# A change to a kernel

A Trainium2 kernel in raw Bass. Each change is traced through the code before it is run; then its result is given, and at the end why.

## The inputs

From the reference program:

~~~python
D_MODEL = 1024
BATCH = 1
SEQ = 512
DEPTH = 2
MEM_LEN = 256
EPS = 1e-6
ATTN_HEADS = 4
ATTN_HEAD_DIM = 64
ATTN_WIDTH = ATTN_HEADS * ATTN_HEAD_DIM
DILATED_PATTERNS = ((128, 1), (512, 4), (2048, 16))
WINDOW_BLOCK = 128
ROPE_THETA = 500000.0
ROPE_DIM = ATTN_HEAD_DIM // 4
CONV_GROUPS = 4
CONV_WIDTH = D_MODEL // 4
CONV_K = 3
GDN_HEADS = 4
GDN_HEAD_DIM = 128
GDN_WIDTH = GDN_HEADS * GDN_HEAD_DIM
GDN_CONV_K = 4
GDN_CHUNK = 64
MIX_WIDTH = ATTN_WIDTH + CONV_WIDTH + GDN_WIDTH
IN_SPLITS = (ATTN_WIDTH, ATTN_WIDTH, ATTN_WIDTH,
             CONV_WIDTH, CONV_WIDTH, CONV_WIDTH,
             GDN_WIDTH, GDN_WIDTH, GDN_WIDTH, GDN_HEADS, GDN_HEADS, GDN_WIDTH)
IN_WIDTH = 3 * ATTN_WIDTH + 3 * CONV_WIDTH + 4 * GDN_WIDTH + 2 * GDN_HEADS
XATTN_HEADS = 4
XATTN_HEAD_DIM = D_MODEL // XATTN_HEADS
XATTN_WIDTH = XATTN_HEADS * XATTN_HEAD_DIM
FFN_HIDDEN = -(-8 * D_MODEL // (3 * 256)) * 256
GRID_W = 64
CTX_LEN = 256
HEAD_DIM = 64
ROPE_THETA_2 = 10000.0
def setup_inputs(seed=0):
    out = dict(first_inputs(seed))
    for name, value in second_inputs(seed + 1).items():
        if name != "x":
            out[name + "_2"] = value
    return out
def setup_inputs(seed=0):
    import zlib
    import numpy as np
    out = dict(_drawn_inputs(seed))
    spreads = {}
    factors = {'gdn_norm': 3.819,
     'norm_xattn_pre': 2.991,
     'norm_xattn_post': 2.98,
     'norm_ffn_pre': 2.729,
     'norm_ffn_post': 3.915,
     'ctx_2': 8.0,
     'c_ctx_2': 3.63,
     'mod_b_2': 8.0,
     'norm_g_2': 8.0,
     'a_q_gain_2': 8.0,
     'a_k_gain_2': 8.0,
     'b_sink_2': 8.0,
     'c_dw_b_2': 60.599,
     'c_ln_g_2': 32.172,
     'c_ln_b_2': 64.0,
     'd_rpb_2': 169.419}
    for name, (base, spread) in spreads.items():
        noise = np.random.default_rng([zlib.crc32(name.encode()), seed]).standard_normal(out[name].shape)
        drawn = base * np.exp(spread * noise) if base else spread * noise
        out[name] = __import__('jax').numpy.asarray(drawn.astype(out[name].dtype))
    for name, factor in factors.items():
        out[name] = (out[name] * factor).astype(out[name].dtype)
    return out
~~~

## The kernel

This version passes the check below. Parts that the changes do not touch are left out, as marked.

~~~python
from contextlib import ExitStack
import numpy as np
import concourse.bass as bass
from concourse import mybir
P = 128
D = 1024
KC = D // P
S = 512
TT = S // P
M = 256
MT = M // P
DEPTH = 2
EPS = 1e-6
AH, AD = 4, 64
# ... lines 15 to 23 left out
CC = 4
CT = 31
NROW = 8
GW = 64
RAW, SPLIT = 3, 3
QG = 2 * P
# ... lines 30 to 93 left out
    def add(self, name, width):
        self.at[name] = (self.n, width)
        self.n += width
# ... lines 97 to 211 left out
def column_mask():
# ... lines 213 to 216 left out
class Book:
# ... lines 218 to 226 left out
    def done(self, name, *key, by=1):
        self.count[name] = self.count.get(name, 0) + by
        self.mark((name, *key), name, self.count[name])
        return self.sem(name), by
    def loaded(self, name, *key):
        return self.done(name, *key, by=16)
    def when(self, *event):
        name, value = self.known.marks[event] if self.known else ("start", 1)
        if name == "bank_free":
            n, use = self.known.jobs[value]
            name, value = f"bank_free{n}", use + 1
        return self.sem(name), value
# ... lines 239 to 253 left out
    def filled(self, *key):
        return self.done("bank_filled", *key)
    def bank(self, eng, banks, *key):
        eng.wait_ge(*self.when("bank_filled", *key))
        return banks[self.known.jobs[key][0] if self.known else 0]
    def freed(self, *key, also=None):
        n = self.known.jobs[key][0] if self.known else 0
        if also:
            self.mark(also, "bank_free", key)
        return self.sem(f"bank_free{n}"), 1
# ... lines 264 to 266 left out
            self.mark(("bank_filled", *key), "w_used", self.tiles)
        return self.sem("w_used"), 1
def build(nc, dram, out, book):
    f32, f32r, i32 = mybir.dt.float32, mybir.dt.float32r, mybir.dt.int32
    ALU, ACT, AX = mybir.AluOpType, mybir.ActivationFunctionType, mybir.AxisListType
    done, loaded, when = book.done, book.loaded, book.when
    pc, cc = param_columns(), const_columns()
    ctx = ExitStack()
# ... lines 275 to 280 left out
    def sb(stack, name, shape, dt=f32):
        return stack.enter_context(nc.sbuf_tensor(name, shape, dt))
    with ctx:
# ... lines 284 to 290 left out
        rstd = sb(ctx, "rstd", [P, S])
# ... lines 292 to 295 left out
        with ExitStack() as a1:
# ... lines 297 to 299 left out
            with ExitStack() as a1n:
                sq = sb(a1n, "sq", [P, 2, S])
                sqacc = sb(a1n, "sqacc", [P, S])
                spread = sb(a1n, "spread", [P, S])
# ... lines 304 to 316 left out
        with ExitStack() as a4:
            sb(a4, "inputs", [P, KC * (S + M) * 2])
            d_bias = sb(a4, "d_bias", [P, 2, 15 * GW])
            col_mask = sb(a4, "col_mask", [P, GW])
# ... lines 321 to 377 left out
        with ExitStack() as u7:
            d_s = sb(u7, "d_s", [P, 6, S + M])
            d_pt = sb(u7, "d_pt", [P, 2, 6, QG])
            with ExitStack() as u6:
# ... lines 382 to 385 left out
                c_g = sb(u6, "c_g", [P, CC, S])
                c_y = sb(u6, "c_y", [P, CC, S])
                with ExitStack() as u6a:
                    c_u = sb(u6a, "c_u", [P, CC, S + CT - 1])
# ... lines 390 to 395 left out
        def C(name, a=0, b=None):
            at, w = cc[name]
            return con[:, at + a:at + (w if b is None else b)]
        def G(name, c):
            return par[:, pc[name][0] + c:pc[name][0] + c + 1]
        def head(ap, h):
            return ap[:, P * h:P * h + P]
        ones, ident = C("ones"), C("ident")
        filled, freed = book.filled, book.freed
        def claim(pe, *key, hold=False):
            return book.claim(pe, banks, *key, hold=hold)
        def bank(eng, *key):
            return book.bank(eng, banks, *key)
# ... lines 409 to 502 left out
        def rms_act(act, key, n, scale=1.0 / D):
# ... lines 504 to 509 left out
        def sum_squares_dve(dve, key, n, after=None):
# ... lines 511 to 540 left out
        def load_sqrt_act(act):
            act.activation(col[:, 15:16], C("eps"), ACT.Sqrt)
        def post_norm_act(act, key, y, after=None, rms=True):
# ... lines 544 to 663 left out
        def attention_dve(dve, key, units, s, before=None, between=None):
# ... lines 665 to 901 left out
        def warm_pe(pe, n, *key):
            b = claim(pe, "warm", *key)
            for _ in range(n):
                mm = pe.matmul(b[:, :], ident, con[:, 0:512], start=True, stop=True)
            mm.then_inc(*freed("warm", *key))
# ... lines 907 to 1058 left out
        def squares_of_act(act, l):
            for i in range(2 * GH):
                w, h = divmod(i, GH)
                act.wait_ge(*when("silu", l, len(GDN) - 1))
                act.activation(square_of(i), g_qkv[:, 3 * h + w, :], ACT.Square).then_inc(*done("l2_sq", l, i))
        def gdn_first_act(act, l):
            b = bank(act, "l2", l)
            act.activation(cols(L2), b[:, 0:NH], ACT.Sqrt, bias=C("eps_q"), scale=float(GD)).then_inc(*done("rms_q", l))
# ... lines 1067 to 1069 left out
            act.activation(cols(EX), cols(EX), ACT.Exp, scale=-1.0).then_inc(*done("exp_z", l))
            act.activation(cols(BE).rearrange("p (n h) -> p n h", h=GH),
                           cols(AB, 2 * NH).rearrange("p (n h) -> p n h", h=2 * GH)[:, :, GH:2 * GH],
                           ACT.Exp, scale=-1.0).then_inc(*done("exp_b", l))
# ... lines 1074 to 1076 left out
            act.activation(cols(EX), cols(EX), ACT.Ln, bias=ones[:, 0:1]).then_inc(*done("ln_z", l))
# ... lines 1078 to 1082 left out
        def gdn_act(act, l):
# ... lines 1084 to 1125 left out
            for n in range(TT):
# ... lines 1127 to 1133 left out
                act.activation(tmp[:, 4 + n, :], b[:, :], ACT.Square).then_inc(*done("o_sq", l, n))
# ... lines 1135 to 1140 left out
        def diag_act(act, l, n):
            if n == 0:
                act.wait_ge(*when("beta_rk2", l))
            else:
                act.wait_ge(*when("bank_filled", "row", l, n - 1, 1))
# ... lines 1146 to 1148 left out
        def out_rms_act(act, l, n):
            act.wait_ge(*when("ms_o", l, n))
            act.activation(cols(L2 + GH * n, GH), cols(L2 + GH * n, GH), ACT.Sqrt).then_inc(*done("rms_o", l, n))
# ... lines 1152 to 1164 left out
        def gdn_rates_dve(dve, l):
# ... lines 1166 to 1174 left out
            dve.reciprocal(cols(BE), cols(BE)).then_inc(*done("beta", l))
        def gdn_decay_dve(dve, l):
# ... lines 1177 to 1179 left out
            dve.tensor_tensor(cols(KD), cols(DC + NH), cols(DC), ALU.subtract).then_inc(*done("kd", l))
        def gdn_dve(dve, l):
            dve.wait_ge(*when("rms_k", l))
            dve.reciprocal(cols(L2 + NH), cols(L2 + NH)).then_inc(*done("rk", l))
# ... lines 1184 to 1195 left out
            def diag(n):
                if n:
                    dve.wait_ge(*when("bank_filled", "row", l, n - 1, 0))
# ... lines 1199 to 1209 left out
            def products(n):
# ... lines 1211 to 1227 left out
                dve.tensor_tensor(xt3, at_mat[:, n, :].rearrange("p (h n) -> p h n", h=GH),
                                  over_heads(C("level0")), ALU.mult).then_inc(*done("level0", l, n))
                level(1, n)
                dve.wait_ge(*when("level0", l, n))
                dve.tensor_tensor(xt3, over_heads(ident), xt3, ALU.subtract).then_inc(*done("xt", l, 0, n))
            def level(s, n):
                if s >= 2:
                    dve.wait_ge(*when("bank_filled", "y", l, s - 1, n))
                dve.tensor_tensor(tmp[:, 4 + n, :].rearrange("p (h n) -> p h n", h=GH),
                                  at_mat[:, n, :].rearrange("p (h n) -> p h n", h=GH),
                                  over_heads(C(f"level{s}")), ALU.mult).then_inc(*done("level", l, s, n))
# ... lines 1239 to 1282 left out
        def out_diag_dve(dve, l, n):
# ... lines 1284 to 1290 left out
            dve.reciprocal(cols(L2 + GH * n, GH), cols(L2 + GH * n, GH)).then_inc(*done("o_inv", l, n))
            dve.wait_ge(*when("o_inv", l, n))
            if n >= 2:
                dve.wait_ge(*when("bank_filled", "o_row", l, n - 2))
# ... lines 1295 to 1314 left out
        def mod_gain_dve(dve, i):
            g = par[:, pc[f"norm_g{i}"][0]:pc[f"norm_g{i}"][0] + KC]
            if i:
                dve.wait_ge(*when("shifted_in", 0, "ctx", KC - 1))
# ... lines 1319 to 1323 left out
        def sums_act(act, key, source):
            for c in range(KC):
# ... lines 1326 to 1328 left out
                act.activation(sq[:, c % 2, :], hT[:, c, :], ACT.Square).then_inc(*done("sq", *key, c))
        def sums_pe(pe, key):
            b = claim(pe, "ssq", *key)
            pe.matmul(b[:, 0:TT], ident, C("zero").broadcast_to([P, TT]), start=True, stop=True)
            for c in range(KC):
                pe.wait_ge(*when("sq", *key, c))
# ... lines 1335 to 1337 left out
                mm.then_inc(*(filled("ssq", *key) if c == KC - 1 else done("sq_summed", *key, c)))
        def ctx_square_act(act):
            act.dma_start(ctx_sq[:, :, :], dram["ctxT"]).then_inc(*loaded("ctx_early"))
        def ctx_squares_act(act):
            act.wait_ge(*when("ctx_early"))
            act.activation(ctx_sq[:, :, :], ctx_sq[:, :, :], ACT.Square).then_inc(*done("ctx_sq"))
# ... lines 1344 to 1352 left out
        def ctx_ssq_pe(pe, i):
# ... lines 1354 to 1357 left out
            mm.then_inc(*filled("ssq", "m2", i, "ctx"))
        def ctx_rms_act(act, i):
            b = bank(act, "ssq", "m2", i, "ctx")
            act.activation(col[:, 8:8 + MT], b[:, 0:MT], ACT.Sqrt, bias=C("eps"), scale=1.0 / D)\
               .then_inc(*freed("ssq", "m2", i, "ctx", also=("rms", "m2", i, "ctx")))
        def ctx_spread_dve(dve, i):
            dve.wait_ge(*when("rms", "m2", i, "ctx"))
            dve.reciprocal(col[:, 10:10 + MT], col[:, 8:8 + MT]).then_inc(*done("rrms", "m2", i, "ctx"))
            dve.wait_ge(*when("rrms", "m2", i, "ctx"))
            for t in range(MT):
                op = dve.tensor_scalar(ctx_spread[:, P * t:P * t + P], ident, col[:, 10 + t:11 + t], None, ALU.mult)
            op.then_inc(*done("spread", "m2", i, "ctx"))
        def ctx_rstd_pe(pe, i):
            pe.wait_ge(*when("spread", "m2", i, "ctx"))
            b = claim(pe, "rstd", "m2", i, "ctx")
            pe.matmul(b[:, :M], ones, ctx_spread[:, :], start=True, stop=True).then_inc(*filled("rstd", "m2", i, "ctx"))
# ... lines 1374 to 1383 left out
        def mod_chunks_dve(dve, i, part, first=0, last=KC):
# ... lines 1385 to 1387 left out
            for c in range(first, last + 1):
                if c < last:
                    if c >= 2:
                        dve.wait_ge(*when("shifted_in", i, p, c - 2))
                    dve.scalar_tensor_tensor(out=t[:, c % 2, sl], in0=stream(p)[:, c, :n],
                                             scalar=mod_gain[:, w, c:c + 1], in1=row[:, :n],
                                             op0=ALU.mult, op1=ALU.mult)\
                       .then_inc(*(freed("rstd", "m2", i, p, also=("scaled", i, p, c)) if c == KC - 1
                                   else done("scaled", i, p, c)))
                if c > first:
                    e = c - 1
                    dve.wait_ge(*when("hi", i, p, e))
                    dve.scalar_tensor_tensor(out=b_lo[:, e, sl], in0=t[:, e % 2, sl],
                                             scalar=mod[:, i, e, w:w + 1], in1=b_hi[:, e, sl].bitcast(f32),
                                             op0=ALU.add, op1=ALU.subtract).then_inc(*done("shifted_in", i, p, e))
# ... lines 1403 to 1417 left out
        def even_in_pe(pe):
            for w, p in enumerate(("lat", "ctx")):
                group_pe(pe, [((0,), both(name)[w]) for name in E_IN[:2]], mod_ready(0, p), last=p == "ctx")
            for i, name in enumerate(E_IN):
                if i >= 2:
                    product(pe, (0,), both(name))
                if 0 <= i - FIRST - 1 < len(NORMED):
                    norm = NORMED[i - FIRST - 1]
                    for p, _, sl, n, _ in PARTS:
                        pe.wait_ge(*when("e_sq", norm, p))
                        b = claim(pe, "e_ssq", norm, p)
                        pe.matmul(b[:, :n], C("head_ones"), e_t[:, (i - FIRST - 1) % 2, sl], start=True, stop=True)\
                          .then_inc(*filled("e_ssq", norm, p))
                if 0 <= i - FIRST < len(TURNS):
# ... lines 1432 to 1436 left out
                    mm.then_inc(*filled("e_vt", values, g))
                for swap in SWAPS_AFTER.get(i, ()):
                    pe.wait_ge(*(when("e_normed", swap, "lat") if swap in NORMED else when("e_in", swap, "lat")))
                    b = claim(pe, "e_swap", swap)
                    pe.matmul(b[:, :], C("rope2"), e_place(swap)[:, LAT], start=True, stop=True)\
                      .then_inc(*filled("e_swap", swap))
        def even_in_act(act):
            for i, name in enumerate(E_IN):
                scale = AD ** -0.5 if name[:2] == "bq" else 1.0
# ... lines 1446 to 1480 left out
        def even_prep_dve(dve):
            dve.tensor_scalar(col[:, 16:17], G("q_gain", 0), AD ** -0.5, None, ALU.mult).then_inc(*done("q_gain8"))
# ... lines 1483 to 1491 left out
        def head_norm_dve(dve, i):
            name = NORMED[i]
            for p, _, sl, n, _ in PARTS:
                dve.wait_ge(*when("e_rms", name, p))
                dve.reciprocal(e_t[:, i % 2, sl], e_t[:, i % 2, sl]).then_inc(*done("e_rrms", name, p))
# ... lines 1497 to 1603 left out
        def odd_squares_act(act):
            for c in range(KC):
# ... lines 1606 to 1608 left out
                if c >= 2:
                    act.wait_ge(*when("sq_added", "m2", 1, "lat", c - 2))
                act.activation(sq[:, c % 2, :], hT[:, c, :], ACT.Square).then_inc(*done("sq", "m2", 1, "lat", c))
# ... lines 1612 to 1614 left out
                act.activation(spread[:, M * (c % 2):M * (c % 2) + M], cT[:, c, :], ACT.Square)\
                   .then_inc(*done("ctx_sq1", c))
        def odd_sum_dve(dve, c):
            square_add_dve(dve, ("m2", 1, "lat"), c)
            dve.wait_ge(*when("ctx_sq1", c))
            x = spread[:, M * (c % 2):M * (c % 2) + M]
# ... lines 1621 to 1626 left out
        def square_add_dve(dve, key, c):
            dve.wait_ge(*when("sq", *key, c))
            if c == 0:
                op = dve.tensor_copy(sqacc[:, :], sq[:, 0, :])
            else:
                dve.wait_ge(*when("sq_added", *key, c - 1))
                op = dve.tensor_tensor(sqacc[:, :], sqacc[:, :], sq[:, c % 2, :], ALU.add)
            op.then_inc(*done("sq_added", *key, c))
        def odd_in_pe(pe):
            group_pe(pe, [((1,), both(name)[0]) for name, *_ in OJ[:2]], mod_ready(1, "lat"))
            for i, (name, _, _, with_ctx) in enumerate(OJ):
# ... lines 1638 to 1644 stand in the diff
                yield from product_steps(pe, (1,), both(name)[:1])
        def odd_gate(i):
            return (c_g if i < CC else d_g)[:, i % CC, :]
        def odd_gate_take_act(act, u):
            i, rest = divmod(u + 2, KC // 2)
            if rest == 0 and 1 <= i <= 2 * CC:
# ... lines 1651 to 1657 stand in the diff
        def odd_gate_split_dve(dve, u):
            i, rest = divmod(u + 1, KC // 2)
            if rest == 0 and 1 <= i <= 2 * CC:
                lo_after(dve, f"{ODD_GATE[i - 1]}/lat", 1)
        def odd_in_act(act):
            for name, _, _, with_ctx in OJ:
                c, kind = int(name[2]), name[:2]
                if kind in LATE:
                    continue
                b = bank(act, f"{name}/lat", 1)
                if kind == "cv":
                    act.activation(c_u[:, c, CT // 2:CT // 2 + S], b[:, :], ACT.Copy)\
                       .then_inc(*freed(f"{name}/lat", 1, also=("c_val", c)))
                elif kind == "cl":
                    act.activation(c_g[:, c, :], b[:, :], ACT.Sigmoid)\
                       .then_inc(*freed(f"{name}/lat", 1, also=("c_glu", c)))
                elif kind == "dq":
                    act.activation(d_q[:, c, :], b[:, :], ACT.Copy, scale=AD ** -0.5)\
                       .then_inc(*freed(f"{name}/lat", 1, also=("dq", c)))
                else:
                    to = d_k if kind == "dk" else d_v
                    act.activation(to[:, c, LAT], b[:, :], ACT.Copy).then_inc(*freed(f"{name}/lat", 1, also=(kind, c, "lat")))
# ... lines 1680 to 1688 stand in the diff
                dve.tensor_tensor(u, u, c_g[:, c, :], ALU.mult).then_inc(*done("c_in", c))
                dve.wait_ge(*when("c_in", c))
                for j in range(CT):
                    if j == 0:
                        op = dve.tensor_scalar(c_y[:, c, :], c_u[:, c, 0:S], G("dw_w", CT * c), G("dw_b", c),
                                               ALU.mult, ALU.add)
                    else:
                        dve.wait_ge(*when("c_tap", c, j - 1))
                        op = dve.scalar_tensor_tensor(out=c_y[:, c, :], in0=c_u[:, c, j:j + S],
                                                      scalar=G("dw_w", CT * c + j), in1=c_y[:, c, :],
# ... lines 1699 to 1704 stand in the diff
                for w, at in ((0, 0), (1, side + S)):
                    dve.memset(c_u[:, c, at:at + side], 0.0).then_inc(*done("c_zero", c, w))
            dve.wait_ge(*when("c_zero", CC - 1, 1))
            taps = conformer_taps_dve(dve)
            for name, _, _, with_ctx in OJ:
                if name[:2] in LATE:
                    continue
                lo_after(dve, f"{name}/lat", 1)
# ... lines 1713 to 1754 stand in the diff
        def odd_turn_pe(pe):
            for kt in range(6):
                pe.wait_ge(*when("dv", CC - 1, "ctx"))
                b = claim(pe, "d_vt", kt)
                for c in range(CC):
                    mm = pe.transpose(b[:, P * c:P * c + P], d_v[:, c, P * kt:P * kt + P], ident)
                mm.then_inc(*filled("d_vt", kt))
        def odd_turn_act(act):
            for kt in range(6):
                b = bank(act, "d_vt", kt)
                act.activation(d_vt[:, kt, :], b[:, :], ACT.Copy).then_inc(*freed("d_vt", kt, also=("d_vt_in", kt)))
        ROWS15, WIDE = 2 * NROW - 1, 127
        def bias_of(h):
# ... lines 1768 to 1775 stand in the diff
                dst = bias_of(h)[GW * half:GW * half + GW, GW:].rearrange("p (r k) -> p r k", k=GW)
                act.dma_start(dst, src).then_inc(*loaded(f"bias_in{h % 4}", h, half))
        def odd_units():
            units = []
            for c in range(CC):
                for t in range(TT):
                    for lane in range(2):
                        h, lo = 2 * c + lane, AD * lane
                        q = d_q[lo:lo + AD, c, P * t:P * t + P]
                        at = GW * (NROW - 1 - 2 * t)
                        units.append({"head": h, "lane": lane, "group": (c, t // 2), "q0": P * t,
# ... lines 1787 to 1795 stand in the diff
                    dve.wait_ge(*when("col_mask"))
                x = bias_of(h)[:, GW:].rearrange("p (r k) -> p r k", k=GW)
                dve.tensor_tensor(x, x, col_mask[:, None, :].broadcast_to([P, ROWS15 - 1, GW]), ALU.add)\
                   .then_inc(*done("bias", h))
                dve.wait_ge(*when("bias", h))
        def odd_take(act, u):
# ... lines 1802 to 1805 left out
            if half and c + 2 < CC:
                act.wait_ge(*when("s_in", "odd", u, 0))
                for lane in range(2):
                    load_bias(act, 2 * c + 4 + lane)
        def odd_out_act(act):
            for i in range(KC + 2):
# ... lines 1812 to 1814 left out
                if i >= 2:
                    c = i - 2
                    act.wait_ge(*when("odd_gated", c))
                    split_act(act, (c_y if c < CC else d_q)[:, c % CC, :], c, ("d_mix",), hi=b_hi)
        def odd_out_dve(dve):
            for c in range(KC):
                dve.wait_ge(*(when("c_silu", c) if c < CC else when("d_out", c - CC, 1)))
                dve.wait_ge(*when("odd_gate", c))
                x = (c_y if c < CC else d_q)[:, c % CC, :]
                dve.tensor_tensor(x, x, odd_gate(c), ALU.mult).then_inc(*done("odd_gated", c))
            for c in range(KC):
                split_dve(dve, (c_y if c < CC else d_q)[:, c % CC, :], c, ("d_mix",), hi=b_hi, lo=b_lo)
        def second_pe(pe):
            warm_pe(pe, 1, "m2", 0)
            sums_pe(pe, ("m2", 0, "lat"))
            warm_pe(pe, 1, "m2_rstd", 0)
            rstd_pe(pe, ("m2", 0, "lat"), S)
            ctx_rstd_pe(pe, 0)
            warm_pe(pe, 1, "even_in")
            even_in_pe(pe)
            warm_pe(pe, 9, "even_att")
# ... lines 1836 to 1838 left out
            warm_pe(pe, 13, "even_out")
            even_out_pe(pe)
            warm_pe(pe, 2, "m2", 1)
            ssq_pe(pe, ("m2", 1, "lat"), S)
            ctx_ssq_pe(pe, 1)
            warm_pe(pe, 1, "m2_rstd", 1)
            rstd_pe(pe, ("m2", 1, "lat"), S)
# ... lines 1846 to 1854 stand in the diff
                         fill=odd_gate_steps(pe), blocks=lambda i: 4)
            warm_pe(pe, 10, "odd_out")
            for c in range(KC):
                product(pe, (1, c), [("d_y", b_hi, b_lo, S)], need=inputs_ready(("d_mix",)) if c == 0 else None)
            ssq_pe(pe, ("final",), S)
            rstd_pe(pe, ("final",), S)
        def second_act(act):
            act.wait_ge(*when("bank_filled", "y", "f_post", DEPTH - 1, KC - 1))
            act.dma_start(cT[:, :, :], dram["ctxT"]).then_inc(*loaded("c_in2"))
            act.dma_start(rope_t[:, :, :], dram["axial"]).then_inc(*loaded("axial"))
            act.dma_start(bmask[:, :], dram["band_mask"]).then_inc(*loaded("bmask"))
            sums_act(act, ("m2", 0, "lat"), lambda c: ("h", "f_post", DEPTH - 1, c))
            rms_act(act, ("m2", 0, "lat"), S)
# ... lines 1868 to 1873 left out
            load_sqrt_act(act)
            odd_squares_act(act)
            rms_act(act, ("m2", 1, "lat"), S)
            ctx_rms_act(act, 1)
            hi_after(act, "e_y/lat", 0, KC - 1)
            mod_high_act(act, 1, PARTS[0])
            mod_high_act(act, 1, PARTS[1], 0, 2)
            for name, *_ in OJ[:2]:
# ... lines 1882 to 1892 stand in the diff
            load_sqrt_act(act)
            for c in range(KC):
                hi_after(act, "d_y", 1, min(c, KC - 1 - SPLIT))
                act.wait_ge(*when("h3", c))
                if c >= 2:
                    act.wait_ge(*when("sq_added", "final", c - 2))
                act.activation(sq[:, c % 2, :], hT[:, c, :], ACT.Square).then_inc(*done("sq", "final", c))
            rms_act(act, ("final",), S)
            for c in range(KC):
                act.wait_ge(*when("out_ready", c))
                act.dma_start(out[:, c, :], hT[:, c, :]).then_inc(*loaded("out", c))
            act.wait_ge(*when("out", KC - 1))
        def second_dve(dve):
            mod_gain_dve(dve, 0)
            dve.wait_ge(*when("c_in2"))
            spread_dve(dve, ("m2", 0, "lat"), S)
# ... lines 1909 to 1917 left out
            spread_dve(dve, ("m2", 1, "lat"), S)
# ... lines 1919 to 1926 left out
            attention_dve(dve, ("odd",), odd_units(), d_s,
                          before=lambda u: bias_dve(dve, u),
# ... lines 1929 to 1940 left out
            b = bank(dve, "rstd", "final")
            for c in range(KC):
                dve.scalar_tensor_tensor(out=hT[:, c, :], in0=hT[:, c, :], scalar=G("final_g", c), in1=b[:, :],
                                         op0=ALU.mult, op1=ALU.mult)\
                   .then_inc(*(freed("rstd", "final", also=("out_ready", c)) if c == KC - 1
# ... lines 1946 to 1955 left out
        def memory_product_pe(pe, l):
# ... lines 1957 to 1964 left out
            for g in range(4):
# ... lines 1966 to 1970 left out
                mm.then_inc(*filled("xvt", l, g))
        def memory_act(act, l):
            act.wait_ge(*when("vn_in", l, TT - 1))
            act.wait_ge(*when("bank_filled", "go", l, TT - 1))
            act.dma_start(m_in[:, :, :], dram["memT"]).then_inc(*loaded("m_in", l))
# ... lines 1976 to 2108 left out
        def modulation_load_act(act, l, c):
            if c >= MOD_RAW:
                act.wait_ge(*when("mod_out", l, c - MOD_RAW))
            act.dma_start(mod_raw[:, c % MOD_RAW, :], dram["mod_tiles"][l, c])\
               .then_inc(*loaded(f"mod_in{c % MOD_RAW}", l, c))
        def modulation_begin_act(act, l):
            act.wait_ge(*when("bank_filled", "up_p", l, FC - 1))
            act.dma_start(mod_cond[:, :, :], dram["cond_rows"].broadcast_to([P, 2, D])).then_inc(*loaded("cond_in", l))
# ... lines 2117 to 2130 left out
        def down_act(act, l):
# ... lines 2132 to 2136 left out
            for what, i in down_order(l):
# ... lines 2138 to 2144 left out
                else:
# ... lines 2146 to 2150 left out
                    act.activation(sq[:, i % 2, :], b[:, :], ACT.Square).then_inc(*done("sq", *key, i))
# ... lines 2152 to 2155 left out
        def down_dve(dve, l):
            first = book.tiles_by["up_p", l, FC - 1]
            key = ("f_post", l)
            for what, i in down_order(l):
# ... lines 2160 to 2165 left out
                else:
                    dve.wait_ge(*when("sq", *key, i))
                    if i == 0:
                        op = dve.tensor_copy(sqacc[:, :], sq[:, 0, :])
                    else:
                        dve.wait_ge(*when("sq_added", *key, i - 1))
                        op = dve.tensor_tensor(sqacc[:, :], sqacc[:, :], sq[:, i % 2, :], ALU.add)
                    op.then_inc(*done("sq_added", *key, i))
        def rope_table_dve(dve):
# ... lines 2175 to 2185 left out
            step(dve.tensor_scalar(ang, r, C("inv_freq"), None, ALU.mult), "ang")
            for w, quarter in ((0, 0.25), (1, 0.0)):
                step(dve.tensor_scalar(n, ang, 1 / two_pi, quarter, ALU.mult, ALU.add), (w, 0))
                step(dve.tensor_scalar(n, n, magic, None, ALU.add), (w, 1))
                step(dve.tensor_scalar(n, n, magic, None, ALU.subtract), (w, 2))
# ... lines 2191 to 2202 left out
        block = ctx.enter_context(nc.Block())
        layers = range(DEPTH)
        @block.tensor
        def _(pe):
            pe.wait_ge(*when("params", 1))
            for l in layers:
                in_product_pe(pe, l)
                gdn_first_pe(pe, l)
                att_prep_pe(pe, l)
                gdn_decay_pe(pe, l)
                attention_pe(pe, ("att", l), att_units(l), s_buf, att_pt,
                             lambda kt, h: [a_vt[:, kt, AD * h:AD * h + AD]],
                             need=[("roped", l, i) for i in range(4)] + [("avt_in", l, 1)],
                             fill=gate_steps(pe, l), blocks=lambda i: 4)
                gdn_pe(pe, l)
                for c in range(KC):
                    product(pe, ("mix_post", l, c), [("y", a_hi, a_lo, S)],
                            need=inputs_ready(("out", l)) if c == 0 else None)
                    if c == 3:
                        ssq_pe(pe, ("mem", l), M)
                    if c == 5:
                        rstd_pe(pe, ("mem", l), M)
                memory_product_pe(pe, l)
                x_product_pe(pe, l)
                attention_pe(pe, ("x", l), x_units(l), x_s, x_tiles,
                             lambda kt, h: [xvt[:, kt, XD * h + P * o:XD * h + P * o + P] for o in range(2)],
                             need=[("xq_in", l, KC - 1), ("xvt_in", l, 3)])
                for c in range(KC):
                    product(pe, ("x_post", l, c), [("y", a_hi, a_lo, S)],
                            need=inputs_ready(("xo", l)) if c == 0 else None)
                warm_pe(pe, 1, "x_post", l)
                ssq_pe(pe, ("x_post", l), S)
                warm_pe(pe, 1, "x_rstd", l)
                rstd_pe(pe, ("x_post", l), S)
                warm_pe(pe, 5, "f", l)
                ffn_pe(pe, l)
                warm_pe(pe, 3, "f_post", l)
                ssq_pe(pe, ("f_post", l), S)
                warm_pe(pe, 1, "f_rstd", l)
# ... lines 2242 to 2247 stand in the diff
            sp.dma_start(par[:, :], dram["params"]).then_inc(*loaded("params", 1))
            load_weights(sp)
        @block.scalar
        def _(act):
            act.dma_start(pos[:, :], dram["positions"].broadcast_to([P, S])).then_inc(*loaded("pos"))
            for c in range(0, KC, 2):
                act.dma_start(hT[:, c:c + 2, :], dram["xT"][:, c:c + 2, :]).then_inc(*loaded(f"h_in{c // 2}"))
            act.wait_ge(*when("params", 1))
            split_hi(act, 1)
            for l in layers:
                for c in range(KC):
                    high_act(act, ("mix", l), f"mix_pre{l}", hT, a_hi, S, h_before(l), c)
                split_hi(act, SPLIT)
                squares_act(act, ("mix", l), lambda c: hT[:, c, :], S)
                for name, _, _ in JOBS[:2]:
                    hi_after(act, name, l)
                rms_act(act, ("mix", l), S)
                hi_after(act, JOBS[2][0], l)
                rstd_act(act, ("mix", l), S)
                if l == 0:
                    rope_table_act(act)
                in_product_act(act, l)
                gdn_first_act(act, l)
                att_prep_act(act, l)
                gdn_decay_act(act, l)
                attention_act(act, ("att", l), att_units(l), s_buf, att_pt, att_take_act(l),
                              between=lambda u: gate_split_act(act, l, u))
                gdn_act(act, l)
                memory_act(act, l)
                memory_norm_act(act, l)
                memory_product_act(act, l)
                attention_act(act, ("x", l), x_units(l), x_s, x_tiles, x_take_act(l))
                post_norm_act(act, ("x_post", l), y_x, after=lambda c: hi_after(act, "y", "x_post", l, c))
                pre_norm_act(act, ("f", l), f"f_pre{l}", hT, a_hi, S, lambda c: ("h", "x_post", l, c),
                             before_rms=[("gate_p", l, 0)])
                hi_after(act, "up_p", l, 0)
                rstd_act(act, ("f", l), S)
                hi_after(act, "up_p", l, 1)
                ffn_act(act, l)
                down_act(act, l)
            second_act(act)
        @block.vector
        def _(dve):
            dve.wait_ge(*when("params", 1))
            split_lo(dve, 1)
            for c in range(KC):
                low_dve(dve, ("mix", 0), "mix_pre0", hT, a_hi, a_lo, S, c)
            split_lo(dve, SPLIT)
            sum_squares_dve(dve, ("mix", 0), S)
            for l in layers:
                for name, _, _ in JOBS[:2]:
                    lo_after(dve, name, l)
                if l == 0:
                    rope_table_dve(dve)
                spread_dve(dve, ("mix", l), S)
                lo_after(dve, JOBS[2][0], l)
                in_product_dve(dve, l)
                gdn_first_dve(dve, l)
                att_prep_dve(dve, l)
                dve.wait_ge(*when("cmask", l))
                attention_dve(dve, ("att", l), att_units(l), s_buf, between=lambda u: gate_take_dve(dve, l, u))
                gdn_dve(dve, l)
                pre_norm_dve(dve, ("mem", l), f"mem{l}", m_in, m_hi, m_lo, M,
                             before_rms=[("y", "mix_post", l, c) for c in range(3)])
                memory_product_dve(dve, l)
                x_product_dve(dve, l)
                attention_dve(dve, ("x", l), x_units(l), x_s)
                for c in range(KC):
                    split_dve(dve, tmp[:, c, :], c, ("xo", l))
                sum_squares_dve(dve, ("x_post", l), S, after=lambda c: lo_after(dve, "y", "x_post", l, c))
                between_layers_dve(dve, ("x_post", l), f"x_post{l}", y_x, ("f", l), f"f_pre{l}")
                lo_after(dve, "gate_p", l, 0)
                spread_dve(dve, ("f", l), S)
                lo_after(dve, "up_p", l, 0)
                ffn_dve(dve, l)
                down_dve(dve, l)
                between_layers_dve(dve, ("f_post", l), f"f_post{l}", tmp,
                                   ("mix", l + 1) if l + 1 < DEPTH else None, f"mix_pre{l + 1}")
            second_dve(dve)
# ... lines 2327 to 2348 left out
def kernel(**inputs):
# ... lines 2350 to 2353 left out
    def program(book):
        nc = bacc.Bacc("TRN2", target_bir_lowering=False, num_devices=1, dynamic_dma_scratch_size=1024)
        dram = {name: nc.dram_tensor(name, a.shape, mybir.dt.from_np(a.dtype), kind="ExternalInput").ap()
# ... lines 2357 to 2366 left out
~~~

## The check

Each version is built for the chip and then run in the instruction-level simulator with its race detector on. The run must end, and the outputs must be finite and agree with the reference within bounds. A version can fail by a data race, a semaphore race, a deadlock, NaN or inf, wrong values, a read of memory that it has not written, or a refusal by the build. The simulator fills memory that was never written with NaN and refuses most reads of bytes that still belong to an earlier tile. The race detector takes semaphore waits and drains, with what follows from them, as order. Queue order serves between TensorE's matmuls and transposes, except in the row-tile case below; on another engine it does not order a compute instruction's write after an earlier compute instruction's read, whatever the distance. It also counts as data races, when nothing orders them, two engines on one PSUM bank and 32-partition quadrant, reads included; two matmuls from different row tiles of one tiling mode into one bank and quadrant; and two Pool instructions in which different Q7 cores both read or both write the same 16 partitions, the cores being counted from each operand's start partition. A wait on an engine's compute instruction covers its earlier compute instructions. Most reads of SBUF or PSUM bytes last written under another tensor's name are refused, padding included.

## Change 1, to the kernel above

~~~diff
--- before.py
+++ after.py
@@ -1638,7 +1638,13 @@
                 if name[:2] not in LATE and i >= 2:
                     product(pe, (1,), both(name) if with_ctx else both(name)[:1],
                             need=mod_ready(1, "ctx") if name == "dk0" else None)
+                if name == MEAN_AFTER:
+                    odd_turn_pe(pe)
+                    conformer_mean_pe(pe)
+                if name == VAR_AFTER:
+                    conformer_var_pe(pe)
         LATE = ("cg", "dg")
+        MEAN_AFTER, VAR_AFTER = "dq0", "dq2"
         ODD_GATE = [f"{kind}{c}" for kind in LATE for c in range(CC)]
         def odd_gate_steps(pe):
             for name in ODD_GATE:
@@ -1651,7 +1657,7 @@
                 name = ODD_GATE[i - 1]
                 b = bank(act, f"{name}/lat", 1)
                 if name[0] == "c":
-                    act.wait_ge(*when("c_in", i - 1))
+                    act.wait_ge(*when(*glu_done(i - 1)))
                 act.activation(odd_gate(i - 1), b[:, :], ACT.Copy)\
                    .then_inc(*freed(f"{name}/lat", 1, also=("odd_gate_raw", i - 1)))
                 hi_after(act, f"{name}/lat", 1)
@@ -1680,9 +1686,36 @@
                     b = bank(act, f"{name}/ctx", 1)
                     act.activation(to[:, c, CTX], b[:, :M], ACT.Copy).then_inc(*freed(f"{name}/ctx", 1, also=(kind, c, "ctx")))
                 hi_after(act, f"{name}/lat", 1)
+                if name == "cl1":
+                    act.wait_ge(*when("bank_filled", "rstd", "m2", 1, "lat"))
+                    for h in range(2):
+                        load_bias(act, h)
+                    act.dma_start(col_mask[:, :], dram["column_mask"]).then_inc(*loaded("col_mask"))
+                if name == MEAN_AFTER:
+                    odd_turn_act(act)
+                    for i in range(CC):
+                        act.wait_ge(*when(*taps_done(i)))
+                    for h in range(2, 4):
+                        load_bias(act, h)
+                    load_sqrt_act(act)
+                    conformer_squares_act(act)
+                if name == VAR_AFTER:
+                    conformer_std_act(act)
+            conformer_silu_act(act)
+        POOL_C = 1
+        ln_flat = d_pt[:, :, :, :].rearrange("p l k q -> p (l k q)")
+        ln_row = ln_flat[:, 5 * S:6 * S]
+        def ln_sq(c):
+            return ln_flat[:, S * (c + 1):S * (c + 2)]
+        def glu_done(c):
+            return ("c_in_pool",) if c == POOL_C else ("c_in", c)
+        def taps_done(c):
+            return ("c_tap_pool", CT - 1) if c == POOL_C else ("c_tap", c, CT - 1)
         def conformer_taps_dve(dve):
             side = CT // 2
             for c in range(CC):
+                if c == POOL_C:
+                    continue
                 dve.wait_ge(*when("c_val", c))
                 dve.wait_ge(*when("c_glu", c))
                 u = c_u[:, c, side:side + S]
@@ -1699,6 +1732,39 @@
                                                       op0=ALU.mult, op1=ALU.add)
                     op.then_inc(*done("c_tap", c, j))
                     yield
+        def conformer_pool(pool):
+            c, side = POOL_C, CT // 2
+            pool.wait_ge(*when("c_zero", CC - 1, 1))
+            pool.wait_ge(*when("shifted_in", 1, "ctx", KC - 1))
+            pool.wait_ge(*when("c_val", c))
+            pool.wait_ge(*when("c_glu", c))
+            u = c_u[:, c, side:side + S]
+            pool.tensor_tensor(u, u, c_g[:, c, :], ALU.mult).then_inc(*done("c_in_pool"))
+            pool.wait_ge(*when("c_in_pool"))
+            for j in range(CT):
+                if j == 0:
+                    op = pool.tensor_scalar(c_y[:, c, :], c_u[:, c, 0:S], G("dw_w", CT * c), G("dw_b", c),
+                                            ALU.mult, ALU.add)
+                else:
+                    pool.wait_ge(*when("c_tap_pool", j - 1))
+                    op = pool.scalar_tensor_tensor(out=c_y[:, c, :], in0=c_u[:, c, j:j + S],
+                                                   scalar=G("dw_w", CT * c + j), in1=c_y[:, c, :],
+                                                   op0=ALU.mult, op1=ALU.add)
+                op.then_inc(*done("c_tap_pool", j))
+            pool.wait_ge(*when("c_tap_pool", CT - 1))
+            for i in range(1, CC):
+                pool.wait_ge(*when(*taps_done(i)))
+                if i == 1:
+                    pool.wait_ge(*when(*taps_done(0)))
+                else:
+                    pool.wait_ge(*when("c_summed", i - 1))
+                pool.tensor_tensor(ln_row, c_y[:, 0, :] if i == 1 else ln_row, c_y[:, i, :], ALU.add)\
+                    .then_inc(*done("c_summed", i))
+            for i in range(1, CC):
+                pool.wait_ge(*when("c_sq", i))
+                if i > 1:
+                    pool.wait_ge(*when("c_sq_summed", i - 1))
+                pool.tensor_tensor(ln_sq(0), ln_sq(0), ln_sq(i), ALU.add).then_inc(*done("c_sq_summed", i))
         def conformer_dve(dve):
             side = CT // 2
             for c in range(CC):
@@ -1713,42 +1779,40 @@
                 if name != "cv0":
                     for _ in range(9 if with_ctx else 6):
                         next(taps, None)
-            for _ in taps:
-                pass
-            b = bank(dve, "c_sum")
-            dve.wait_ge(*when("c_tap", CC - 1, CT - 1))
-            dve.tensor_scalar(sqacc[:, :], b[:, :], 1.0 / (CC * P), None, ALU.mult)\
-               .then_inc(*freed("c_sum", also=("c_mean",)))
-            dve.wait_ge(*when("c_mean"))
-            for c in range(CC):
-                dve.tensor_tensor(c_y[:, c, :], c_y[:, c, :], sqacc[:, :], ALU.subtract).then_inc(*done("c_centred", c))
-            dve.wait_ge(*when("c_std"))
-            dve.reciprocal(spread[:, :], spread[:, :]).then_inc(*done("c_rstd"))
-            dve.wait_ge(*when("c_rstd"))
-            for c in range(CC):
-                dve.wait_ge(*when("c_centred", c))
-                dve.scalar_tensor_tensor(out=c_y[:, c, :], in0=c_y[:, c, :], scalar=G("ln_g", c), in1=spread[:, :],
-                                         op0=ALU.mult, op1=ALU.mult).then_inc(*done("c_scaled", c))
-        def conformer_pe(pe):
+                if name == MEAN_AFTER:
+                    for _ in taps:
+                        pass
+                    b = bank(dve, "c_sum")
+                    for c in range(CC):
+                        op = dve.scalar_tensor_tensor(out=c_y[:, c, :], in0=b[:, :], scalar=-1.0 / (CC * P),
+                                                      in1=c_y[:, c, :], op0=ALU.mult, op1=ALU.add)
+                        op.then_inc(*(freed("c_sum", also=("c_centred", c)) if c == CC - 1
+                                      else done("c_centred", c)))
+                    bias_dve(dve, 0)
+                if name == VAR_AFTER:
+                    dve.wait_ge(*when("c_std"))
+                    dve.reciprocal(ln_row, ln_row).then_inc(*done("c_rstd"))
+                    dve.wait_ge(*when("c_rstd"))
+                    for c in range(CC):
+                        dve.scalar_tensor_tensor(out=c_y[:, c, :], in0=c_y[:, c, :], scalar=G("ln_g", c), in1=ln_row,
+                                                 op0=ALU.mult, op1=ALU.mult).then_inc(*done("c_scaled", c))
+        def conformer_mean_pe(pe):
             b = claim(pe, "c_sum")
-            for c in range(CC):
-                pe.wait_ge(*when("c_tap", c, CT - 1))
-                mm = pe.matmul(b[:, :], ones, c_y[:, c, :], start=c == 0, stop=c == CC - 1)
-            mm.then_inc(*filled("c_sum"))
+            pe.wait_ge(*when("c_summed", CC - 1))
+            pe.matmul(b[:, :], ones, ln_row, start=True, stop=True).then_inc(*filled("c_sum"))
+        def conformer_var_pe(pe):
             b = claim(pe, "c_var")
-            for c in range(CC):
-                pe.wait_ge(*when("c_sq", c))
-                mm = pe.matmul(b[:, :], ones, sq[:, c % 2, :], start=c == 0, stop=c == CC - 1)
-                mm.then_inc(*(filled("c_var") if c == CC - 1 else done("c_sq_used", c)))
-        def conformer_act(act):
+            pe.wait_ge(*when("c_sq_summed", CC - 1))
+            pe.matmul(b[:, :], ones, ln_sq(0), start=True, stop=True).then_inc(*filled("c_var"))
+        def conformer_squares_act(act):
             for c in range(CC):
                 act.wait_ge(*when("c_centred", c))
-                if c >= 2:
-                    act.wait_ge(*when("c_sq_used", c - 2))
-                act.activation(sq[:, c % 2, :], c_y[:, c, :], ACT.Square).then_inc(*done("c_sq", c))
+                act.activation(ln_sq(c), c_y[:, c, :], ACT.Square).then_inc(*done("c_sq", c))
+        def conformer_std_act(act):
             b = bank(act, "c_var")
-            act.activation(spread[:, :], b[:, :], ACT.Sqrt, bias=C("eps"), scale=1.0 / (CC * P))\
+            act.activation(ln_row, b[:, :], ACT.Sqrt, bias=C("eps"), scale=1.0 / (CC * P))\
                .then_inc(*freed("c_var", also=("c_std",)))
+        def conformer_silu_act(act):
             for c in range(CC):
                 act.wait_ge(*when("c_scaled", c))
                 act.activation(c_y[:, c, :], c_y[:, c, :], ACT.Silu, bias=G("ln_b", c)).then_inc(*done("c_silu", c))
@@ -1768,8 +1832,6 @@
             return (d_bias if h % 4 < 2 else d_bias2)[:, h % 2, :]
         def load_bias(act, h):
             rows = dram["rpb_rows"]
-            if h == 0:
-                act.wait_ge(*when("c_silu", CC - 1))
             for half in range(2):
                 src = bass.AP(rows.tensor, (h * ROWS15 + 1 - half) * GW * WIDE + GW - 1,
                               [[WIDE - 1, GW], [GW * WIDE, ROWS15 - 1], [1, GW]])
@@ -1787,9 +1849,11 @@
                                       "parts": [(0, S, [(q, d_k[lo:lo + AD, c, LAT])], bias_of(h)[:, at:at + S]),
                                                 (S, M, [(q, d_k[lo:lo + AD, c, CTX])], None)]})
             return units
+        bias_added = set()
         def bias_dve(dve, u):
-            if u % (2 * TT):
+            if u % (2 * TT) or ("bias", u // TT) in bias_added:
                 return
+            bias_added.add(("bias", u // TT))
             for h in (u // TT, u // TT + 1):
                 dve.wait_ge(*when(f"bias_in{h % 4}", h, 1))
                 if h == 0:
@@ -1846,9 +1910,6 @@
             ctx_rstd_pe(pe, 1)
             warm_pe(pe, 1, "odd_in")
             odd_in_pe(pe)
-            conformer_pe(pe)
-            odd_turn_pe(pe)
-            warm_pe(pe, 8, "odd_att")
             attention_pe(pe, ("odd",), odd_units(), d_s, pair_tiles(d_pt),
                          lambda kt, h: [d_vt[:, kt, AD * h:AD * h + AD]],
                          need=[("d_vt_in", 5), ("dq", CC - 1), ("dk", CC - 1, "ctx")],
@@ -1882,11 +1943,6 @@
                 hi_after(act, f"{name}/lat", 1)
             mod_high_act(act, 1, PARTS[1], 2)
             odd_in_act(act)
-            conformer_act(act)
-            odd_turn_act(act)
-            for h in range(4):
-                load_bias(act, h)
-            act.dma_start(col_mask[:, :], dram["column_mask"]).then_inc(*loaded("col_mask"))
             attention_act(act, ("odd",), odd_units(), d_s, pair_tiles(d_pt), odd_take,
                           between=lambda u: odd_gate_take_act(act, u))
             odd_out_act(act)
@@ -2242,6 +2298,9 @@
                 rstd_pe(pe, ("f_post", l), S)
                 warm_pe(pe, 5 if l + 1 < DEPTH else 3, "mix", l + 1)
             second_pe(pe)
+        @block.gpsimd
+        def _(pool):
+            conformer_pool(pool)
         @block.sync
         def _(sp):
             sp.dma_start(con[:, :], dram["consts"]).then_inc(*loaded("params", 0))
~~~

### Trace

1. Hunks in diff order.
 - `odd_in_pe`: after job `"dq0"`, `odd_turn_pe` and `conformer_mean_pe` run; after `"dq2"`, `conformer_var_pe`. Banks `d_vt`, `c_sum`, `c_var` move earlier.
 - `odd_gate_take_act`: the wait on `c_in` goes through `glu_done`.
 - `odd_in_act`: loads for heads 0 and 1 plus `col_mask` after `"cl1"`; turns, tap waits, heads 2 and 3, and squares after `"dq0"`; std after `"dq2"`; silu at the end. `ln_row` and `ln_sq` are views of `d_pt`.
 - `conformer_taps_dve`: skips c=1. `conformer_pool` is new on Pool, with `c_in_pool`, `c_tap_pool`, `c_summed`, `c_sq_summed`.
 - `conformer_dve`: centring straight from PSUM, early `bias_dve(dve, 0)`, scaling after `"dq2"`.
 - PE and ACT conformer functions: one matmul per statistic, with `sq` and `spread` no longer used there.
 - `load_bias`: the `c_silu` wait goes. `bias_dve`: a set stops the second add.
 - `second_pe`, `second_act`: old calls and warm-up removed. A `gpsimd` block is added.

2. View bounds. `d_pt` is [P, 2, 6, 256], 3072 floats. `ln_row` is 2560:3072. `ln_sq(0)` is 512:1024, `ln_sq(1)` 1024:1536, `ln_sq(3)` 2048:2560. They are disjoint and inside the tensor, and each has a write before any read under the name `d_pt`: Pool writes `ln_row` at i=1, reading `c_y[:, 0, :]` in its place; ACT writes every `ln_sq(c)`. No allocation grows.

3. Pool operands. All are SBUF, fp32, starting at partition 0 over 128 partitions, so each Q7 core reads and writes its own 16. No PSUM operand appears: the mean is read from PSUM by DVE and the variance by ACT. `scalar_tensor_tensor` and `tensor_scalar` with [P, 1] pointers on Pool: the Trainium skill does not say that Pool lacks them. This stays as a small build risk.

4. Pool taps. Are the halo, value and gate of c=1 written? Pool waits `c_zero` of the last channel, which covers the earlier DVE memsets, then `c_val` 1 and `c_glu` 1. The in-place product signals `c_in_pool` and Pool waits for it. Tap 0 writes `c_y[:, 1, :]`; tap 1 waits `c_tap_pool` 0; tap 15 waits 14; tap 30 waits 29. The final wait on tap 30 precedes the sums. The params reach Pool through DVE, which waited for them before the memsets. These close on printed waits.

5. Does ACT overwrite `c_g[:, 1, :]` while Pool reads it? The gate for cg1 has i=2 and waits `glu_done(1)`, which is `("c_in_pool",)`. The other channels keep `c_in`. Closed.

6. DVE taps now run c=0, 2, 3. Does channel 2 begin so early that DVE blocks on a product needing its own later split? With six taps per job, channel 0 ends at the 31st `next`, and the 32nd asks for `c_val` 2 and `c_glu` 2. That falls in the sixth tap group. In a cv/cl order per channel, cl2 is already behind it. The order of `OJ` is left out, so this is an arithmetic fit only. The ctx jobs take 9 each: seven early groups give 42, eight dk/dv groups give 72, and 114 covers the 93 taps left.

7. `odd_turn_pe` waits `when("dv", CC - 1, "ctx")` after dq0. A cycle exists only if dv3 follows dq0 in `OJ`. That list is left out and no printed line gives the order, so no fault rests on it.

8. Sums. i=1 waits Pool's channel and `taps_done(0)`; i=2 waits `("c_tap", 2, 30)` and `c_summed` 1; i=3 waits `("c_tap", 3, 30)` and `c_summed` 2. PE waits `c_summed` 3 and reads `ln_row`. At dq0 DVE drains `taps` before asking for `c_sum`, so PE, Pool and DVE form a chain and not a cycle. ACT takes the six `d_vt` banks before it waits for taps, so the claims of PE are released too.

9. Centring. Does DVE read its own taps without a completion wait now that the `c_tap` wait is gone? `bank_filled` of `c_sum` follows `c_summed` 3, which follows tap 30 of every channel. Pool's reads of `c_y` are behind the same event, so the in-place writes are ordered. in0 is the only PSUM tensor input, and y − sum/512 is the old value. The bank is freed on the fourth instruction; `("c_centred", 3)` is marked on that free and 0..2 on the counter.

10. Variance. ACT squares wait `c_centred` c. Pool's i=1 waits `c_sq` 1, which covers square 0, then i=2 and i=3 wait the previous sum. PE waits `c_sq_summed` 3 and reads `ln_sq(0)`. The sum is complete: 0+1+2+3.

11. ACT std overwrites `ln_row`, earlier read by the `c_sum` matmul. ACT waits `c_var` filled, a later PE instruction, which covers the read. DVE then waits `c_std`, takes the reciprocal in place and waits `c_rstd`. Scaling overwrites `c_y`: `c_std` follows all ACT squares and, through them, all centring writes. The removed per-channel `c_centred` wait is covered.

12. Attention reuses `d_pt`. ACT has waited every `c_scaled` in silu and `c_var` before that, so DVE reads of `ln_row` and PE and Pool reads of `ln_sq` are behind any ACT write. The attention writers are left out.

13. First writes to `d_pt`. Could they hit bytes of an earlier phase still read? Pool waits `shifted_in` 1/ctx/7 before anything; the ACT squares are downstream. What lies under those bytes is left out; the printed wait covers all modulation.

14. Bias loads. The region of `d_bias` may hold `sq`, `sqacc`, `spread`, since `a1n` closes before `a4` opens. The old guard was silu because `sqacc` and `spread` served the conformer; neither does now. Their last readers before odd_in are the m2 sums and `rstd` matmul; ACT waits `("bank_filled", "rstd", "m2", 1, "lat")` and has taken cl1, a later PE job. Heads 2 and 3 wait all taps, which covers a `c_u` overlap. Where `t` and `d_vt` lie is left out; an overlap with `d_vt` is not shown.

15. `bias_dve(dve, 0)` at dq0 waits bias loads issued by ACT at cl1, so no cycle. It adds and waits both `bias` events. At attention u=0 the set holds ("bias", 0) and returns; u=8 is new and runs. The set is created inside `build`, so a second build of the program starts empty. No double add.

16. The dq2 step: ACT takes dq2 then `c_var`; PE issues dq2 then var; DVE does dq2's split then waits `c_std`. ACT's squares were finished at dq0 and Pool needs only them. No cycle. New semaphores are four, against one dropped, `c_sq_used`.

17. Weighing. No printed line gives a fault. The riskiest new access is ACT's `ln_row` write over PE's operand, closed by `bank(act, "c_var")`. The remaining doubt is in the left-out `OJ` order, in the address overlaps under the early loads and turns, and in Pool's `scalar_tensor_tensor`. The forecast is a pass.

Verdict before the run: it passes the check (chance of passing: 77 in 100).

### Result

The version was refused by the build.

~~~text
ValueError: I-14534: Engine Pool is invalid for TensorScalarPtr instruction. Must be DVE. A scalar_tensor_tensor runs only on the Vector engine (DVE), and the compiler refuses the program. Use nc.vector.scalar_tensor_tensor
  line 2418, in program: build(nc, dram, out, book)
  line 2301, in build: @block.gpsimd
  line 2303, in _: conformer_pool(pool)
  line 1750, in conformer_pool: op = pool.scalar_tensor_tensor(out=c_y[:, c, :], in0=c_u[:, c, j:j + S],
~~~

## Trying a fix

Step 3 left Pool's `scalar_tensor_tensor` as a small build risk and did not settle it. The message refuses it: line 1750, in `conformer_pool`, forms `c_u` times the `dw_w` weight plus `c_y`, an instruction that only DVE may run. The change set this off by moving channel 1's taps to Pool. Tap 0's `tensor_scalar` was built before that line without complaint. A repair must give taps 1 to 30 a product and a sum as separate Pool instructions, with a place for the product. `c_g[:, 1, :]` serves: after `c_in_pool` its gate has been consumed, and ACT writes it again only for cg1. Moving the taps back to DVE would undo the change. The other printed Pool calls are `tensor_tensor`.

~~~diff
--- before.py
+++ after.py
@@ -1709,5 +1709,5 @@
             return ln_flat[:, S * (c + 1):S * (c + 2)]
         def glu_done(c):
-            return ("c_in_pool",) if c == POOL_C else ("c_in", c)
+            return ("c_tap_pool", CT - 1) if c == POOL_C else ("c_in", c)
         def taps_done(c):
             return ("c_tap_pool", CT - 1) if c == POOL_C else ("c_tap", c, CT - 1)
@@ -1748,7 +1748,8 @@
                 else:
                     pool.wait_ge(*when("c_tap_pool", j - 1))
-                    op = pool.scalar_tensor_tensor(out=c_y[:, c, :], in0=c_u[:, c, j:j + S],
-                                                   scalar=G("dw_w", CT * c + j), in1=c_y[:, c, :],
-                                                   op0=ALU.mult, op1=ALU.add)
+                    pool.tensor_scalar(c_g[:, c, :], c_u[:, c, j:j + S], G("dw_w", CT * c + j), None, ALU.mult)\
+                        .then_inc(*done("c_tap_pool", "product", j))
+                    pool.wait_ge(*when("c_tap_pool", "product", j))
+                    op = pool.tensor_tensor(c_y[:, c, :], c_y[:, c, :], c_g[:, c, :], ALU.add)
                 op.then_inc(*done("c_tap_pool", j))
             pool.wait_ge(*when("c_tap_pool", CT - 1))
~~~

No Pool `scalar_tensor_tensor` remains. Each sum waits for its product, and each product for the previous sum, so the scratch has no overlap. Both share the `c_tap_pool` semaphore, whose last count is 61, and no memory is added. The cg1 gate now waits for the last tap, which ACT already awaits at dq0, so no new cycle arises. The doubt lies in faults that the refusal hid: the left-out `OJ` order and address overlaps under the early loads. Chance of passing: 77 in 100.

The patched version passed the check.

The run confirms that Pool's separate product and sum build and pass the check; the patched version was not run on a chip. The patch cures the fault for the check and keeps channel 1 on Pool. The `glu_done` line was not tested alone and repeats order that ACT already has from its tap wait.

## Why change 1 failed

The rule comes from the builder: the fused multiply-and-add of `scalar_tensor_tensor` belongs to the Vector engine, whatever its operands. Before the change the printed taps were all issued on `dve`, in `conformer_taps_dve`, so they kept the rule. Moving `POOL_C` to Pool took that protection away while leaving the form of the instruction as it was.

On a chip. The build refuses this version, so no program exists and nothing reaches a chip.

The trace in hindsight. Step 3 reached the deciding line and let it go: "This stays as a small build risk." It left an open question open and treated `scalar_tensor_tensor` and `tensor_scalar` alike. The printed code showed a contrast: the visible `scalar_tensor_tensor` calls before the change are on `dve`, and the diff puts one on `pool`. That is a warning, not a proof. Step 17 then listed this doubt last, and its "No printed line gives a fault" is false: the diff prints the call that the build refuses.

Step 6 counts rightly: seven groups of six and eight of nine give 114 against 93 taps for three channels. Its placing of the 32nd `next` in "the sixth tap group" holds if the first six groups are six-tap groups; the order of `OJ` is not printed, and the step said so. Step 16's "four" new semaphores agree with the diff: `c_in_pool`, `c_tap_pool`, `c_summed` and `c_sq_summed`. The patched version adds no semaphore, since its products count on `c_tap_pool`.

To carry over. When a change moves work from the Vector engine to Pool, check each instruction form by itself against the engines that accept it. Here `tensor_scalar` and `tensor_tensor` were accepted on Pool, while the fused `scalar_tensor_tensor` was refused.
